# A change to a kernel

A Trainium2 kernel in raw Bass. Each change is traced through the code before it is run; then its result is given, and at the end why.

## The inputs

From the reference program:

~~~python
D_MODEL = 1024
BATCH = 1
SEQ = 1024
DEPTH = 1
MEM_LEN = 256
HEAD_DIM = 64
EPS = 1e-6
N_LRU_HEADS = 6
D_LRU = N_LRU_HEADS * HEAD_DIM
CONV_WIDTH = 4
LRU_C = 8.0
N_SWA_HEADS = 6
N_SWA_KV = 2
SWA_GROUP = N_SWA_HEADS // N_SWA_KV
D_SWA = N_SWA_HEADS * HEAD_DIM
D_SWA_KV = N_SWA_KV * HEAD_DIM
WINDOW = 128
BLOCK = 128
N_MEM_HEADS = 4
D_MEM = N_MEM_HEADS * HEAD_DIM
D_MIX = D_LRU + D_SWA + D_MEM
D_IN = 2 * D_LRU + D_SWA + 2 * D_SWA_KV + D_MEM
N_EXPERTS = 32
TOP_K = 4
D_FF = D_MODEL
SWIGLU_ALPHA = 1.702
SWIGLU_LIMIT = 7.0
MOE_BLOCK = 128
kernel_name = "hymba_style_rglru_swa_sink_mem_moe"
_drawn_inputs = setup_inputs
def setup_inputs(seed: int = 0) -> dict:
    key = jax.random.key(seed)
    ks = jax.random.split(key, 32)
    f32 = jnp.float32
    L = DEPTH
    def nrm(k, shape, scale):
        return jax.random.normal(k, shape, f32) * scale
    def gain(k, shape):
        return 1.0 + 0.05 * jax.random.normal(k, shape, f32)
    u = jax.random.uniform(ks[8], (L, D_LRU), f32, 0.9, 0.999)
    a0 = u ** (1.0 / LRU_C)
    lam = jnp.log(a0) - jnp.log1p(-a0)
    return {
        "x": jax.random.normal(ks[0], (BATCH, SEQ, D_MODEL), f32),
        "mem": jax.random.normal(ks[1], (BATCH, MEM_LEN, D_MODEL), f32),
        "g_mix": gain(ks[2], (L, D_MODEL)),
        "w_in": nrm(ks[3], (L, D_MODEL, D_IN), D_MODEL ** -0.5),
        "conv_w": nrm(ks[4], (L, CONV_WIDTH, D_LRU), CONV_WIDTH ** -0.5),
        "conv_b": nrm(ks[5], (L, D_LRU), 0.02),
        "lru_wa": nrm(ks[6], (L, N_LRU_HEADS, HEAD_DIM, HEAD_DIM), HEAD_DIM ** -0.5),
        "lru_ba": nrm(ks[7], (L, D_LRU), 0.02),
        "lru_wx": nrm(ks[9], (L, N_LRU_HEADS, HEAD_DIM, HEAD_DIM), HEAD_DIM ** -0.5),
        "lru_bx": nrm(ks[10], (L, D_LRU), 0.02),
        "lru_lambda": lam,
        "q_norm_swa": gain(ks[11], (L, HEAD_DIM)),
        "k_norm_swa": gain(ks[12], (L, HEAD_DIM)),
        "swa_sinks": nrm(ks[13], (L, N_SWA_HEADS), 0.5),
        "g_mem": gain(ks[14], (L, D_MODEL)),
        "w_mem_kv": nrm(ks[15], (L, D_MODEL, 2 * D_MEM), D_MODEL ** -0.5),
        "q_norm_mem": gain(ks[16], (L, HEAD_DIM)),
        "k_norm_mem": gain(ks[17], (L, HEAD_DIM)),
        "g_out_lru": gain(ks[18], (L, D_LRU)),
        "g_out_swa": gain(ks[19], (L, D_SWA)),
        "g_out_mem": gain(ks[20], (L, D_MEM)),
        "w_out": nrm(ks[21], (L, D_MIX, D_MODEL), D_MIX ** -0.5),
        "g_ffn": gain(ks[22], (L, D_MODEL)),
        "w_router": nrm(ks[23], (L, D_MODEL, N_EXPERTS), D_MODEL ** -0.5),
        "b_router": nrm(ks[24], (L, N_EXPERTS), 0.01),
        "w1": nrm(ks[25], (L, N_EXPERTS, D_MODEL, 2 * D_FF), D_MODEL ** -0.5),
        "b1": nrm(ks[26], (L, N_EXPERTS, 2 * D_FF), 0.02),
        "w2": nrm(ks[27], (L, N_EXPERTS, D_FF, D_MODEL), D_FF ** -0.5),
        "b2": nrm(ks[28], (L, N_EXPERTS, D_MODEL), 0.02),
    }
def setup_inputs(seed=0):
    import zlib
    import numpy as np
    out = dict(_drawn_inputs(seed))
    spreads = {}
    factors = {'lru_ba': 6.807, 'lru_bx': 3.945, 'swa_sinks': 6.046, 'b1': 6.773, 'b2': 7.801}
    for name, (base, spread) in spreads.items():
        noise = np.random.default_rng([zlib.crc32(name.encode()), seed]).standard_normal(out[name].shape)
        drawn = base * np.exp(spread * noise) if base else spread * noise
        out[name] = __import__('jax').numpy.asarray(drawn.astype(out[name].dtype))
    for name, factor in factors.items():
        out[name] = (out[name] * factor).astype(out[name].dtype)
    return out
~~~

## The kernel

This version passes the check below. Parts that the changes do not touch are left out, as marked.

~~~python
from contextlib import ExitStack
import concourse.bass as bass
from concourse import mybir
F32 = mybir.dt.float32
F32R = mybir.dt.float32r
F16 = mybir.dt.float16
BF16 = mybir.dt.bfloat16
I32 = mybir.dt.int32
U32 = mybir.dt.uint32
ALU = mybir.AluOpType
ACT = mybir.ActivationFunctionType
AX_X = mybir.AxisListType.X
P = 128
D = 1024
S = 1024
NT = S // P
KD = D // P
MEM = 256
DH = 64
NQ = 6
NM = 4
DL = 384
LT = DL // P
# ... lines 24 to 26 left out
HALF = 512
# ... lines 28 to 34 left out
SLOT = 2048
NSLOT = 12
RAW = 6
# ... lines 38 to 41 left out
LRU, GATE, Q, K, V, QM = 0, 3, 6, 9, 10, 11
NCT = 13
# ... lines 44 to 46 left out
C_EPS, C_SP8, C_NSP8 = 52, 53, 56
NVEC = 10 + 8
NPOOLC = 11
NRT = 3
def hymba_layer(nc, x, mem, g_mix, w_in, conv_w, conv_b, lru_wa, lru_ba, lru_wx, lru_bx, lru_lambda,
# ... lines 52 to 54 left out
    with ExitStack() as ctx:
        def sb(name, shape, dt=F32):
            return ctx.enter_context(nc.sbuf_tensor(name, shape, dt))
        def sem(name):
            return ctx.enter_context(nc.semaphore(name))
        ring = sb("ring", [P, RAW * SLOT])
# ... lines 61 to 90 left out
        uT = sb_early("uT", [P, NCT, S])
        xh = sb_early("xh", [P, NT, D])
        wB = ring[:, 0:7168].rearrange("p (k c) -> p k c", k=KD)
        mem_sb = ring[:, 7168:9216].rearrange("p (t d) -> p t d", t=2)
        sqtmp = ring[:, 9216:11264].rearrange("p (i t) -> p i t", i=2)
        band = ring[:, 11264:11776].rearrange("p (i k) -> p i k", i=2)
# ... lines 97 to 99 left out
        lru_tmp = work[:, 0:6144].rearrange("p (i t) -> p i t", i=6)
        scores_sb = ring[:, 0:4608].rearrange("p (b h k) -> p b h k", b=3, h=NQ)
        probsT = ring[:, 4608:6144].rearrange("p (j q) -> p j q", j=12)
        o_sb = ring[:, 6144:6912].rearrange("p (b c) -> p b c", b=2)
        o_sq = ring[:, 11776:12160]
        xs = uT[:, 5:9, :]
        w_mem = uT[:, 9:13, :].rearrange("p a b -> p (a b)").rearrange("p (k c) -> p k c", k=KD)
# ... lines 107 to 119 stand in the diff
        sinkb = sb_early("sinkb", [P, NQ])
        vecs = sb_early("vecs", [P, 64])
        vrow = sb_early("vrow", [NCOL, P])
        def col(i, n=1):
            return vecs[:, i:i + n]
        lamt = sb_early("lamt", [P, 6, LT])
# ... lines 126 to 128 left out
        uflat = uT[:, :, :].rearrange("p a b -> p (a b)")
        xrow = [uT[:, GATE + i, :] for i in range(2)]
        gbc = uT[:, GATE + 2, :]
        xrT = [uT[:, 9 + i, :].rearrange("p (k t) -> p k t", k=KD) for i in range(2)]
# ... lines 133 to 136 left out
        gatesT, b2_sb = uT[:, 11, :], uT[:, 12, :]
        b1_raw = uT[:, 0:2, :].rearrange("p a b -> p (a b)")
        early.close()
        w_hi = [sb(f"w_hi{i}", [P, 4, HALF], F32R) for i in range(SPLIT)]
        w_lo = [sb(f"w_lo{i}", [P, 4, HALF], F32R) for i in range(SPLIT)]
        xg = sb("xg", [P, 2, XW])
        onehot = sb("onehot", [P, NT, PASS], F16)
        iota_s = sb("iota_s", [P, S + PASS], F16)
# ... lines 145 to 147 left out
        limit = sb("limit", [P, HALF // 2, 2])
        for n, tiles in (("xT_hi", xT_hi), ("xT_lo", xT_lo)):
            tiles.append(sb(f"{n}1", [P, KD, P], F32R))
        actT_hi, actT_lo = ([sb(f"{n}{g}", [P, KD, P], F32R) for g in range(2)] for n in ("actT_hi", "actT_lo"))
        sel = sb("sel", [P, P], F32R)
        hm = sb("hm", [P, 2, 2, HALF])
        gel, act = (sb(n, [P, 2, 2, HALF // 2]) for n in ("gel", "act"))
        y = sb("y", [P, 2, D])
        ps = ctx.enter_context(nc.psum_tensor("ps", [P, 8, HALF], F32))
# ... lines 157 to 162 stand in the diff
        gates_out, init_out = sem("gates_out"), sem("init_out")
        pool_const = sem("pool_const")
        dve_const = sem("dve_const")
        pool_step, dve_step = sem("pool_step"), sem("dve_step")
        sq_sum = sem("sq_sum")
        ms_ready = sem("ms_ready")
        rt_ready = sem("rt_ready")
        scaled = sem("scaled")
        tr_done, tr_out = sem("tr_done"), sem("tr_out")
        mkv_done, mkv_out = sem("mkv_done"), sem("mkv_out")
        in_done, in_out = sem("in_done"), sem("in_out")
        conv_done = sem("conv_done")
        gate_mm, gate_act = sem("gate_mm"), sem("gate_act")
        ab_ready, frac_ready, root_ready = sem("ab_ready"), sem("frac_ready"), sem("root_ready")
        gelu_done, ylru, lru_sq, lru_ss = sem("gelu_done"), sem("ylru"), sem("lru_sq"), sem("lru_ss")
        nsq, nss, nroot, normed = sem("nsq"), sem("nss"), sem("nroot"), sem("normed")
        sc_done, sc_out, nmx_ready, exp_done, sink_in, sink_exp = map(
            sem, "sc_done sc_out nmx_ready exp_done sink_in sink_exp".split())
        pt_done, pt_act, pt_dve, pv_done, o_ready, o_ss, yt_done, yt_out = map(
            sem, "pt_done pt_act pt_dve pv_done o_ready o_ss yt_done yt_out".split())
        grp_ms, grp_root, grp_rs = sem("grp_ms"), sem("grp_root"), sem("grp_rs")
        op_done, op_out, h_sq, h_ms, h_root, xr_ready = map(
            sem, "op_done op_out h_sq h_ms h_root xr_ready".split())
        xt_done, xt_out, lg_done, lg_out = map(sem, "xt_done xt_out lg_done lg_out".split())
        ex_in, ex_done, mask_ready, pos_done, gates_ready, gt_done, gt_out, init_mm, init_ready = map(
            sem, "ex_in ex_done mask_ready pos_done gates_ready gt_done gt_out init_mm init_ready".split())
        ptab_ready, ttab_ps, ttab_ready = sem("ptab_ready"), sem("ttab_ps"), sem("ttab_ready")
        slot_in = [sem(f"slot_in{i}") for i in range(RAW)]
        hi_ready = sem("hi_ready")
        raw_done = [sem(f"raw_done{i}") for i in range(RAW)]
        w_used, y_half = sem("w_used"), sem("y_half")
        b1_in, b1_zero, b1_plus, b1_hi, b1_lo, sel_ready = map(sem, "b1_in b1_zero b1_plus b1_hi b1_lo sel_ready".split())
        onehot_ready, ids_done, idx_ready, idxcur_ready, gate_copied = map(
            sem, "onehot_ready ids_done idx_ready idxcur_ready gate_copied".split())
        xg_in = sem("xg_in")
        (scattered, h_free, gel_ready, act_ready, at_done,
         ahi_ready, alo_ready, combined, xgt_done, xhi_ready, xlo_ready) = (
            [sem(f"{n}{g}") for g in range(2)] for n in
            ("scattered h_free gel_ready act_ready at_done "
             "ahi_ready alo_ready combined xgt_done xhi_ready xlo_ready").split())
# ... lines 203 to 210 stand in the diff
        norm_units = [(h, n) for h in range(2) for n, (_, w, _) in enumerate(normt) if h < w // HALF]
        items = [(kind, b) for b in range(NT) for kind in ("swa", "mem")]
        def heads(kind):
            return NQ if kind == "swa" else NM
        def score_banks(kind):
            return [(h, h + 1) for h in range(0, heads(kind), 2)]
# ... lines 217 to 234 left out
        def slot(s):
            return ring[:, (s % RAW) * SLOT:(s % RAW + 1) * SLOT].rearrange("p (k c) -> p k c", k=4)
        vector_rows = [(base, k, 0, P, v[0].rearrange("(k p) -> k p", p=P)) for base, v, k in (
            (C_GMIX, g_mix, KD), (C_GMEM, g_mem, KD), (C_CONVB, conv_b, LT), (C_BA, lru_ba, LT), (C_BX, lru_bx, LT),
            (C_LAM, lru_lambda, LT), (C_GOL, g_out_lru, LT), (C_GOS, g_out_swa, LT), (C_GOM, g_out_mem, 2))]
        vector_rows += [(C_CONVW, 12, 0, P, conv_w[0].rearrange("w (k p) -> (w k) p", p=P))]
        vector_rows += [(base, 1, half * DH, DH, v) for base, v in (
            (C_QS, q_norm_swa), (C_KS, k_norm_swa), (C_QM, q_norm_mem), (C_KM, k_norm_mem)) for half in range(2)]
        assert len(vector_rows) == NVEC
# ... lines 244 to 248 left out
        def _(sp):
            load_vectors(sp, 0)
            sp.dma_start(mem_sb, mem[0].rearrange("(t p) d -> p t d", p=P)).then_inc(mem_in, 16)
            xv = x[0].rearrange("(t p) d -> p t d", p=P)
            sp.dma_start(xh[:, 0:4, :], xv[:, 0:4, :]).then_inc(x_in[0], 16)
# ... lines 254 to 263 stand in the diff
            sp.wait_ge(kz_zero, 5)
            for g in range(2):
# ... lines 266 to 271 stand in the diff
                if s < 8:
                    src = w1v[bass.ds(e, 1), :, 4 * (s % 2):4 * (s % 2) + 4, HALF * (s // 2):HALF * (s // 2) + HALF]
                else:
# ... lines 275 to 281 stand in the diff
            sp.wait_ge(o_ss, len(items))
            for s in range(4):
                load_slot(0, s)
            sp.wait_ge(op_done, 6 * NT)
            sp.wait_ge(padded, 2)
            sp.dma_start(b2_sb[0:E, :], b2[0]).then_inc(b2_in, 16)
            sp.wait_ge(b1_zero, 1)
            for half in range(2):
                sp.dma_start(b1_raw[half * E:(half + 1) * E, :], b1[0]).then_inc(b1_in, 16)
            sp.wait_ge(ttab_ready, 1)
            for s in range(4, RAW):
                load_slot(0, s)
            for i in range(NT):
                sp.wait_ge(init_ready, 2 * i + 2)
                sp.dma_start(out[0, i * P:(i + 1) * P, :], xh[:, i, :]).then_inc(init_out, 16)
            sp.wait_ge(init_out, 16 * NT)
            total = sp.value_load(ttab[0:1, TALL:TALL + 1], min_val=1, max_val=NPASS)
            with sp.Fori(0, total) as p:
                e_now = sp.value_load(ttab[0:1, bass.ds(p + TE, 1)], min_val=0, max_val=E - 1)
                e_next = sp.value_load(ttab[0:1, bass.ds(p + (TE + 1), 1)], min_val=0, max_val=E - 1)
                for s in range(RAW, RAW + NSLOT):
                    sp.wait_ge(raw_done[s % RAW], p * (NSLOT // RAW) + s // RAW)
                    load_slot(e_now if s < NSLOT else e_next, s % NSLOT)
        @block.gpsimd
        def _(po):
# ... lines 307 to 311 left out
            po.memset(gate_w[:, :, :, :], 0.0).then_inc(pool_step, 1)
            po.wait_ge(pool_step, 6)
            po.affine_select(out=ident[:, :], in_=ident[:, :], compare_op=ALU.not_equal, fill=1.0, base=0,
                             pattern=[[-1, P]], channel_multiplier=1).then_inc(pool_const, 1)
            for half in range(2):
                po.wait_ge(pool_const, half + 1)
                po.memset(headcol[half * DH:(half + 1) * DH, NH + half:NH + half + 1], 1.0).then_inc(pool_const, 1)
            po.wait_ge(pool_const, 3)
            po.affine_select(out=band[:, :, P:2 * P], in_=band[:, :, P:2 * P], compare_op=ALU.is_ge, fill=-1e30,
                             base=0, pattern=[[0, 2], [-1, P]], channel_multiplier=1).then_inc(pool_const, 1)
            po.affine_select(out=band[:, 0, 0:P], in_=band[:, 0, 0:P], compare_op=ALU.is_gt, fill=-1e30,
                             base=0, pattern=[[1, P]], channel_multiplier=-1).then_inc(pool_const, 1)
            po.memset(band[:, 1, 0:P], -1e30).then_inc(pool_const, 1)
            po.affine_select(out=tri[:, :], in_=onesb[:, :], compare_op=ALU.is_gt, fill=0.0, base=0,
                             pattern=[[1, P]], channel_multiplier=-1).then_inc(pool_const, 1)
            po.iota(iota_e[:, :], [[1, E]], base=0, channel_multiplier=0,
                    allow_small_or_imprecise_dtypes=True).then_inc(pool_const, 1)
            po.iota(iota_p[:, :], [[0, 1]], base=0, channel_multiplier=1,
                    allow_small_or_imprecise_dtypes=True).then_inc(pool_const, 1)
            po.iota(tokid[:, :], [[P, NT]], base=1, channel_multiplier=1,
                    allow_small_or_imprecise_dtypes=True).then_inc(pool_const, 1)
            for g, w in enumerate((lru_wa, lru_wx)):
                for half in range(2):
                    po.dma_start(gate_w[half * DH:(half + 1) * DH, g, :, half * DH:(half + 1) * DH],
                                 w[0, half::2].rearrange("h i j -> i h j")).then_inc(gw_in, 16)
# ... lines 337 to 359 stand in the diff
            for i in range(NT):
                po.wait_ge(xr_ready, i + 1)
                po.dma_start(xrows[i * P:(i + 1) * P, 0:D], xrow[i % 2]).then_inc(xrow_out[i % 2], 16)
            for i in range(2):
                po.wait_ge(xrow_out[i], 16 * NT // 2)
# ... lines 365 to 370 left out
            po.iota(iota_s[:, :], [[1, S + PASS]], base=0, channel_multiplier=0,
# ... lines 372 to 382 left out
            def gather_x():
                po.wait_ge(zeroed, 2)
                for g in range(2):
                    po.reg_add(last_row, none_reg, S - 1)
# ... lines 387 to 395 left out
            with po.Fori(0, total) as p:
# ... lines 397 to 399 left out
                def body(groups):
                    po.tensor_tensor(idx_cur[:, :], idx_next[:, :], no_index[:, :], ALU.add).then_inc(idxcur_ready, 1)
# ... lines 402 to 407 left out
                    for g in groups:
                        po.wait_ge(combined[g], before[g] * 2 + 4)
                        po.reg_add(last_row, none_reg, S - 1)
                        po.indirect_dma_start(out=out[0], out_offset=by_index(idx_cur, g), in_=y[:, g, :],
                                              in_offset=None, bounds_check=last_row, oob_is_err=False,
                                              compute_op=ALU.add).then_inc(scattered[g], 16)
# ... lines 414 to 421 left out
        def _(act_e):
            load_vectors(act_e, 1)
            def root_of_mean(n):
                a, b = ((0, 2), (2, 6), (6, 10))[n]
                act_e.wait_ge(ms_ready, n + 1)
                act_e.activation(st[:, 32 + a:32 + b], st[:, 16 + a:16 + b], ACT.Sqrt).then_inc(rt_ready, 1)
            act_e.wait_ge(mem_in, 16)
            for t in range(2):
                if t:
                    act_e.wait_ge(sq_sum, 1)
                act_e.activation(sqscr, mem_sb[:, t, :], ACT.Square, accum_out=st[:, t:t + 1]).then_inc(sq_sum, 1)
            root_of_mean(0)
            act_e.wait_ge(lam_in, 1)
            act_e.activation(lamt[:, 1, :], lamt[:, 1, :], ACT.Exp).then_inc(lam_exp, 1)
            for h in range(2):
                act_e.wait_ge(x_in[h], 16)
                for t in range(4):
                    i = 4 * h + t
                    act_e.wait_ge(sq_sum, i + 2)
                    act_e.activation(sqscr, xh[:, i, :], ACT.Square,
                                     accum_out=st[:, 2 + i:3 + i]).then_inc(sq_sum, 1)
# ... lines 443 to 447 left out
            def take_unit(i):
                h, c = units[i]
                act_e.wait_ge(in_done, i + 1)
                if i == 0:
                    act_e.wait_ge(sq_sum, 10)
                act_e.activation(uT[:, c, h * HALF:(h + 1) * HALF], ps[:, i % 4, :], ACT.Copy).then_inc(in_out, 1)
            def lru_gates(c):
                for g, bias in ((0, C_BA), (1, C_BX)):
# ... lines 456 to 492 stand in the diff
                act_e.wait_ge(nmx_ready, j + 1)
                if j >= 3:
                    act_e.wait_ge(o_ready, j - 2)
                for h in range(nh):
                    act_e.activation(scores_sb[:, j % 3, h, :], scores_sb[:, j % 3, h, :], ACT.Exp,
                                     bias=nmx[j % 3][:, h:h + 1],
                                     accum_out=row_sums[j % 3][:, h:h + 1]).then_inc(exp_done, 1)
                if kind == "swa":
                    act_e.wait_ge(sink_in, b + 1)
                    act_e.activation(sinkx[b % 2], sinkx[b % 2], ACT.Exp).then_inc(sink_exp, 1)
# ... lines 503 to 510 left out
            def take_o(j):
                kind, b = items[j]
                w = heads(kind) * DH
# ... lines 514 to 528 left out
            act_e.activation(grp[:, 0:24], grp[:, 0:24], ACT.Sqrt).then_inc(grp_root, 1)
            for i in range(NT):
# ... lines 531 to 533 left out
                act_e.activation(sqtmp[:, 0, :], xh[:, i, :], ACT.Square, accum_out=st[:, i:i + 1]).then_inc(h_sq, 1)
                act_e.wait_ge(h_ms, i + 1)
                act_e.activation(st[:, 16 + i:17 + i], st[:, 8 + i:9 + i], ACT.Sqrt).then_inc(h_root, 1)
# ... lines 537 to 543 left out
            act_e.activation(ex[:, :, :], ex[:, :, :], ACT.Exp).then_inc(ex_done, 1)
            for i in range(2):
                act_e.wait_ge(gt_done, 4 * i + 4)
                act_e.wait_ge(padded, 2)
                act_e.activation(gatesT[0:E, i * HALF:(i + 1) * HALF], ps[0:E, i, :], ACT.Copy).then_inc(gt_out, 1)
# ... lines 549 to 567 left out
            with act_e.Fori(0, total) as p:
# ... lines 569 to 573 left out
                def body(groups):
# ... lines 575 to 594 left out
                    def combine(b):
# ... lines 596 to 601 left out
                        for g in groups:
                            act_e.activation(y[:, g, b * HALF:(b + 1) * HALF], ps[:, y_bank(groups, g, b), :], ACT.Copy,
                                             scale=gate_cur[:, g:g + 1]).then_inc(combined[g], 1)
# ... lines 605 to 628 left out
        def _(pe):
            pe.wait_ge(pool_const, 1)
# ... lines 631 to 639 left out
            pe.wait_ge(scaled, 1)
# ... lines 641 to 647 left out
            def x_transposes(h):
                pe.wait_ge(scaled, 2 + h)
# ... lines 650 to 668 left out
            def unit(i):
                h, c = units[i]
                if i < 4:
                    pe.wait_ge(mkv_out, i + 1)
                else:
                    pe.wait_ge(in_out, i - 3)
                pe.wait_ge(tr_out, 4 + 8 * (h + 1))
                if c < 6:
                    pe.wait_ge(wA_in[c // 3], 16)
                    w = wA[:, :, c * P:(c + 1) * P]
                else:
                    pe.wait_ge(wB_in[{K: 0, V: 0, Q: 1, Q + 1: 1, Q + 2: 1}.get(c, 2)], 16)
                    w = wB[:, :, (c - 6) * P:(c - 5) * P]
                if c == V:
                    for t in range(4):
                        for k in range(KD):
                            m = pe.matmul(ps[:, i % 4, t * P:(t + 1) * P], xnT[:, k, (4 * h + t) * P:(4 * h + t + 1) * P],
                                          w[:, k, :], start=k == 0, stop=k == KD - 1)
                else:
                    for k in range(KD):
                        m = pe.matmul(ps[:, i % 4, :], w[:, k, :], xnT[:, k, h * HALF:(h + 1) * HALF],
                                      start=k == 0, stop=k == KD - 1)
                m.then_inc(in_done, 1)
            def gate_products(c):
                pe.wait_ge(conv_done, c + 1)
                pe.wait_ge(gw_in, 64)
                if c == 0:
                    pe.wait_ge(tr_out, 20)
                else:
# ... lines 698 to 726 stand in the diff
                kind, b = items[j]
                for k, hs in enumerate(score_banks(kind)):
                    u = scb[j] + k
                    if u >= 4:
                        pe.wait_ge(sc_out, u - 3)
                    for n, h in enumerate(hs):
                        lo = P if kind == "swa" and b == 0 else 0
                        if kind == "swa":
                            qs = uT[:, Q + h // 2, b * P:(b + 1) * P]
                            keys = kz[h // 3][h % 2][:, (b - 1) * P + lo:(b + 1) * P]
                        else:
                            qs = uT[:, QM + h // 2, b * P:(b + 1) * P]
                            keys = kmz[:, h, :]
# ... lines 740 to 755 left out
            def values(j):
# ... lines 757 to 761 left out
                for h in range(heads(kind)):
                    parts = [1] if kind == "swa" and b == 0 else [0, 1]
                    for part in parts:
                        if kind == "swa":
                            v = uT[:, V, (b - 1 + part) * P + (h // 3) * DH:(b - 1 + part) * P + (h // 3 + 1) * DH]
                        else:
                            v = vm[:, part, h * DH:(h + 1) * DH]
                        m = pe.matmul(ps[:, 6, h * DH:(h + 1) * DH], probsT[:, 2 * h + part, :], v,
# ... lines 770 to 789 left out
            pe.wait_ge(lru_sq, LT)
# ... lines 791 to 797 left out
            pe.wait_ge(lru_gained, LT)
# ... lines 799 to 990 left out
        def _(dve):
# ... lines 992 to 999 left out
            lam = col(C_LAM, LT)
# ... lines 1001 to 1004 left out
            for n, (a, b) in enumerate(((0, 2), (2, 6), (6, 10))):
                dve.wait_ge(sq_sum, b)
                dve.tensor_scalar(st[:, 16 + a:16 + b], st[:, a:b], 1.0 / D, EPS, ALU.mult, ALU.add).then_inc(ms_ready, 1)
# ... lines 1008 to 1011 left out
                for t in range(a, b):
                    if t < 2:
                        m = dve.tensor_scalar(ms[:, t, :], mem_sb[:, t, :], st[:, 16 + t:17 + t], None, ALU.mult)
                    else:
                        m = dve.tensor_scalar(xs[:, (t - 2) % 4, :], xh[:, t - 2, :], st[:, 16 + t:17 + t], None, ALU.mult)
                m.then_inc(scaled, 1)
                if n == 0:
                    for k in range(0, KD, 2):
                        dve.wait_ge(tr_done, k // 2 + 1)
                        for kk in range(2):
                            m = dve.tensor_scalar(memT_v[:, k + kk, :], ps[:, 4 + (k // 2) % 4, kk * MEM:(kk + 1) * MEM],
                                                  col(C_GMEM + k + kk), None, ALU.mult)
                        m.then_inc(tr_out, 1)
                else:
                    h = n - 1
                    for k in range(KD):
                        u = 4 + 8 * h + k
                        dve.wait_ge(tr_done, u + 1)
                        dve.tensor_scalar(xnT[:, k, h * HALF:(h + 1) * HALF], ps[:, 4 + u % 4, :], col(C_GMIX + k), None,
                                          ALU.mult).then_inc(tr_out, 1)
            dve.wait_ge(lam_exp, 1)
            link(dve.tensor_scalar(L[2], L[1], 2.0, None, ALU.add))
# ... lines 1034 to 1036 left out
            link(dve.tensor_scalar(L[4], L[3], 1.0 / 17, 1.0 / 15, ALU.mult, ALU.add))
            for d in (13, 11, 9, 7, 5, 3, 1):
                link(dve.tensor_tensor(L[4], L[4], L[3], ALU.mult))
                link(dve.tensor_scalar(L[4], L[4], 1.0 / d, None, ALU.add))
            link(dve.scalar_tensor_tensor(out=L[4], in0=L[4], scalar=2.0, in1=L[2], op0=ALU.mult, op1=ALU.mult))
            link(dve.scalar_tensor_tensor(out=L[4], in0=L[0], scalar=0.0, in1=L[4], op0=ALU.max, op1=ALU.add))
# ... lines 1043 to 1052 stand in the diff
                                                 in1=xc[:, back:S], op0=ALU.mult, op1=ALU.add)
# ... lines 1054 to 1074 stand in the diff
                               rroot[0:NH, h * HALF:(h + 1) * HALF]).then_inc(rroot_ready, 1)
            for u, (h, n) in enumerate(norm_units):
# ... lines 1077 to 1083 stand in the diff
                                                     in1=ps[r, 4 + u % 4, :].rearrange("p (a b) -> p a b", a=2),
                                                     op0=ALU.mult, op1=ALU.mult)
                    m.then_inc(normed, 1)
                else:
# ... lines 1088 to 1093 stand in the diff
            link(dve.tensor_scalar(st[:, 88:94], sinkb[:, :], -1.0, None, ALU.mult))
            def softmax_in(j):
                kind, b = items[j]
                nh = heads(kind)
                sc = scores_sb[:, j % 3, 0:nh, :]
                for k, hs in enumerate(score_banks(kind)):
                    n = len(hs)
                    dve.wait_ge(sc_done, scb[j] + k + 1)
                    if j == 0 and k == 0:
                        dve.wait_ge(in_done, len(units))
# ... lines 1104 to 1107 left out
                    if kind == "swa":
# ... lines 1109 to 1113 left out
                        dve.scalar_tensor_tensor(out=dst, in0=src, scalar=scale, in1=mk,
                                                 op0=ALU.mult, op1=ALU.add).then_inc(sc_out, 1)
                    else:
                        dve.tensor_scalar(dst, src, scale, None, ALU.mult).then_inc(sc_out, 1)
# ... lines 1118 to 1120 left out
                if kind == "swa":
# ... lines 1122 to 1124 left out
                    dve.tensor_tensor(sinkx[b % 2], mx, sinkb[:, :], ALU.add).then_inc(sink_in, 1)
                else:
                    dve.tensor_scalar(mx, mx, -1.0, None, ALU.mult).then_inc(nmx_ready, 1)
            def softmax_out(j):
# ... lines 1129 to 1132 left out
                if kind == "swa":
                    dve.wait_ge(sink_exp, b + 1)
                    link(dve.tensor_tensor(sums, sums, sinkx[b % 2], ALU.add))
# ... lines 1136 to 1140 left out
            def normalise(j):
# ... lines 1142 to 1148 left out
                dve.tensor_tensor(o_sb[:, j % 2, 0:nh * DH].rearrange("p (h d) -> p h d", h=nh),
                                  ps[:, 6, 0:nh * DH].rearrange("p (h d) -> p h d", h=nh),
                                  sums.rearrange("p (h a) -> p h a", a=1).to_broadcast([P, nh, DH]),
                                  ALU.mult).then_inc(o_ready, 1)
            def take_y(j):
                kind, b = items[j]
                dve.wait_ge(yt_done, j + 1)
                base, g = (Q, C_GOS) if kind == "swa" else (QM, C_GOM)
                for t in range(heads(kind) // 2):
                    dve.tensor_scalar(uT[:, base + t, b * P:(b + 1) * P], ps[:, 7, t * P:(t + 1) * P], col(g + t), None,
                                      ALU.mult).then_inc(yt_out, 1)
            softmax_in(0)
            softmax_in(1)
            for j in range(len(items)):
# ... lines 1163 to 1172 stand in the diff
            dve.wait_ge(o_ss, len(items))
            dve.wait_ge(lru_ss, 1)
            link(dve.tensor_scalar(grp[:, 0:8], ps[:, 0, 0:NT], 1.0 / DL, EPS, ALU.mult, ALU.add))
            sso = st[:, 96:112].rearrange("p (b two) -> p two b", two=2)
            link(dve.tensor_scalar(grp[:, 8:16], sso[:, 0, :], 1.0 / DL, EPS, ALU.mult, ALU.add))
            dve.tensor_scalar(grp[:, 16:24], sso[:, 1, :], 1.0 / (NM * DH), EPS, ALU.mult, ALU.add).then_inc(grp_ms, 1)
# ... lines 1179 to 1184 stand in the diff
                        dve.wait_ge(op_done, n + 1)
                        if g:
                            dve.wait_ge(op_out, n - 1)
                        hh = xh[:, i, half * HALF:(half + 1) * HALF]
                        dve.scalar_tensor_tensor(out=hh, in0=ps[:, 2 * g + half, :], scalar=grp[:, 8 * g + i:8 * g + i + 1],
                                                 in1=hh, op0=ALU.mult, op1=ALU.add).then_inc(op_out, 1)
            def ffn_norm(i):
                dve.wait_ge(h_sq, i + 1)
                dve.tensor_scalar(st[:, 8 + i:9 + i], st[:, i:i + 1], 1.0 / D, EPS, ALU.mult, ALU.add).then_inc(h_ms, 1)
# ... lines 1194 to 1198 left out
                dve.scalar_tensor_tensor(out=xrow[i % 2], in0=xh[:, i, :], scalar=st[:, 24 + i:25 + i], in1=gbc,
                                         op0=ALU.mult, op1=ALU.mult).then_inc(xr_ready, 1)
            def take_logits(i):
                dve.wait_ge(lg_done, i + 1)
                dve.tensor_tensor(lg[:, i, :], ps[:, 7, 0:E], b_rt[:, :], ALU.add).then_inc(lg_out, 1)
# ... lines 1204 to 1222 left out
            for k in range(1, TOPK):
                link(dve.tensor_tensor(tmpe[:, :, :], ie, idxf[:, :, k:k + 1].to_broadcast([P, NT, E]), ALU.is_equal))
                link(dve.tensor_tensor(mask[:, :, :], mask[:, :, :], tmpe[:, :, :], ALU.add))
# ... lines 1226 to 1228 left out
            link(dve.tensor_reduce(st[:, 0:NT], gates[:, :, :], AX_X, ALU.add))
# ... lines 1230 to 1234 left out
            link(dve.scalar_tensor_tensor(out=posm[:, :, :], in0=ps[:, 2, 0:NT * E].rearrange("p (t e) -> p t e", t=NT),
                                          scalar=1.0, in1=mask[:, :, :], op0=ALU.add, op1=ALU.mult))
            link(dve.tensor_scalar(posm[:, :, :], posm[:, :, :], -1.0, None, ALU.add))
            link(dve.tensor_copy(cnt[:, :], ps[:, 3, 0:E]))
            link(dve.tensor_scalar(npass[:, :], cnt[:, :], 0.0, None, ALU.is_gt))
            for j in range(1, MAXPART):
                link(dve.scalar_tensor_tensor(out=npass[:, :], in0=cnt[:, :], scalar=float(j * PASS), in1=npass[:, :],
                                              op0=ALU.is_gt, op1=ALU.add))
# ... lines 1243 to 1274 left out
            def make_idx(n, bank):
# ... lines 1276 to 1278 left out
                dve.scalar_tensor_tensor(out=idx_next[:, :], in0=ps[:, bank, 0:2], scalar=-1.0, in1=pad[:, :],
                                         op0=ALU.add, op1=ALU.add).then_inc(idx_ready, 1)
# ... lines 1281 to 1296 left out
            dve.tensor_scalar(odd, odd, 1.0, None, ALU.add).then_inc(b1_plus, 1)
            for u in range(2 * NT):
# ... lines 1299 to 1301 left out
                dve.tensor_tensor(hh, ps[:, 2 + u % 2, :], hh, ALU.add).then_inc(init_ready, 1)
# ... lines 1303 to 1310 left out
            with dve.Fori(0, total) as p:
# ... lines 1312 to 1318 left out
                def body(groups):
# ... lines 1320 to 1351 left out
                    def select_expert():
                        dve.tensor_tensor(sel[:, :], ident[:, bass.ds(e, 1)].to_broadcast([P, P]),
                                          ident[:, bass.ds(e + E, 1)].to_broadcast([P, P]), ALU.add).then_inc(sel_ready, 1)
# ... lines 1355 to 1413 left out
~~~

## The check

Each version is built for the chip and then run in the instruction-level simulator with its race detector on. The run must end, and the outputs must be finite and agree with the reference within bounds. A version can fail by a data race, a semaphore race, a deadlock, NaN or inf, wrong values, a read of memory that it has not written, or a refusal by the build. The simulator fills memory that was never written with NaN and refuses most reads of bytes that still belong to an earlier tile.

## Change 1, to the kernel above

~~~diff
--- before.py
+++ after.py
@@ -107,13 +107,14 @@
         ms = uT[:, 3:5, :]
         sqscr = uT[:, 0, :]
         memT_v = uT[:, 1:3, :].rearrange("p a b -> p (a b)").rearrange("p (k t) -> p k t", k=KD)
-        kz = [[ring[:, 7168 + g * S:7168 + (g + 1) * S], lru_tmp[:, 2 * g, :]] for g in range(2)]
-        kmz = lru_tmp[:, 1, :].rearrange("p (h m) -> p h m", h=NM)
+        kz = [[lru_tmp[:, 1, :], lru_tmp[:, 0, :]], [ring[:, 8192:9216], lru_tmp[:, 2, :]]]
+        kmz = ring[:, 7168:8192].rearrange("p (h m) -> p h m", h=NM)
+        lru_s = xh[:, 0:6, :]
         ones = sb_early("ones", [P, P])
         NH = 14
         headcol = sb_early("headcol", [P, 2 * NH])
-        headrow = ring[:, 6144:7040].rearrange("p (a b) -> p a b", a=NH)
-        rroot = ring[:, 4608:5632]
+        headrow = xh[:, 7, 0:NH * DH].rearrange("p (a b) -> p a b", a=NH)
+        rroot = xh[:, 6, :]
         gate_w = sb_early("gate_w", [P, 2, LT, P])
         w_rt = sb_early("w_rt", [P, KD, E])
         b_rt = sb_early("b_rt", [P, E])
@@ -157,6 +158,8 @@
         mem_in, w_mem_in, vec_in, rt_in, wout_in, kz_in, b2_in, gbc_in = map(
             sem, "mem_in w_mem_in vec_in rt_in wout_in kz_in b2_in gbc_in".split())
         x_in = [sem(f"x_in{i}") for i in range(2)]
+        x_again = [sem(f"x_again{i}") for i in range(2)]
+        scanned = sem("scanned")
         wA_in = [sem(f"wA_in{i}") for i in range(2)]
         wB_in = [sem(f"wB_in{i}") for i in range(3)]
         xrow_out = [sem(f"xrow_out{i}") for i in range(2)]
@@ -203,8 +206,8 @@
         vec_ps, vec_ready, lam_in, lam_exp, gw_in, rroot_ready, spread, lru_gained, kz_zero, padded = map(
             sem, "vec_ps vec_ready lam_in lam_exp gw_in rroot_ready spread lru_gained kz_zero padded".split())
         zeroed, moe_step = sem("zeroed"), sem("moe_step")
-        units = [(h, c) for h in range(2) for c in range(6)]
-        units += [(h, c) for c in (K, V) for h in range(2)] + [(h, c) for c in (Q, Q + 1, Q + 2, QM, QM + 1) for h in range(2)]
+        units = [(h, LRU + c) for h in range(2) for c in range(LT)]
+        units += [(h, c) for c in (K, Q, Q + 1, Q + 2, QM, QM + 1, GATE, GATE + 1, GATE + 2, V) for h in range(2)]
         upos = {u: i for i, u in enumerate(units)}
         normt = [(uT[:, K, :], S, C_KS), (km[:, :, :].rearrange("p a b -> p (a b)"), 2 * MEM, C_KM)]
         normt += [(uT[:, Q + i, :], S, C_QS) for i in range(3)] + [(uT[:, QM + i, :], S, C_QM) for i in range(2)]
@@ -254,10 +257,12 @@
             sp.dma_start(w_mem, w_mem_kv[0].rearrange("(k p) c -> p k c", p=P)).then_inc(w_mem_in, 16)
             sp.dma_start(xh[:, 4:8, :], xv[:, 4:8, :]).then_inc(x_in[1], 16)
             wv = w_in[0].rearrange("(k p) c -> p k c", p=P)
-            for i in range(2):
+            def load_wA(i):
                 sp.dma_start(wA[:, :, i * DL:(i + 1) * DL], wv[:, :, i * DL:(i + 1) * DL]).then_inc(wA_in[i], 16)
+            load_wA(0)
             for i, (a, b) in enumerate(((384, 640), (0, 384), (640, 896))):
                 sp.dma_start(wB[:, :, a:b], wv[:, :, 768 + a:768 + b]).then_inc(wB_in[i], 16)
+            load_wA(1)
             sp.wait_ge(in_done, len(units))
             sp.dma_start(w_out_sb, w_out[0].rearrange("(k p) c -> p k c", p=P)).then_inc(wout_in, 16)
             sp.wait_ge(normed, norm_units.index((1, 0)) + 1)
@@ -266,6 +271,10 @@
                 for half in range(2):
                     sp.dma_start(kz[g][half][half * DH:(half + 1) * DH, :],
                                  uT[g * DH:(g + 1) * DH, K, :]).then_inc(kz_in, 16)
+            sp.wait_ge(spread, len(norm_units))
+            sp.wait_ge(scanned, LT)
+            for i in range(2):
+                sp.dma_start(xh[:, 4 * i:4 * i + 4, :], xv[:, 4 * i:4 * i + 4, :]).then_inc(x_again[i], 16)
             w1v = w1[0].rearrange("e (k p) c -> e p k c", p=P)
             w2v = w2[0].rearrange("e (k p) c -> e p k c", p=P)
             def load_slot(e, s):
@@ -275,7 +284,7 @@
                     src = w2v[bass.ds(e, 1), :, 2 * (s - 8):2 * (s - 8) + 2, :]
                 dst = slot(s) if s < 8 else slot(s).rearrange("p (k b) c -> p k (b c)", k=2)
                 sp.dma_start(dst, src.rearrange("o p k c -> (o p) k c")).then_inc(slot_in[s % RAW], 16)
-            sp.wait_ge(ylru, 2 * LT)
+            sp.wait_ge(ylru, LT)
             sp.dma_start(gbc, g_ffn.to_broadcast([P, D])).then_inc(gbc_in, 16)
             sp.wait_ge(lru_ss, 1)
             sp.wait_ge(yt_out, ytc[-1])
@@ -337,23 +346,21 @@
             po.dma_start(b_rt[:, :], b_router.to_broadcast([P, E])).then_inc(rt_in, 16)
             po.dma_start(sinkb[:, :], swa_sinks.to_broadcast([P, NQ])).then_inc(rt_in, 16)
             po.dma_start(w_rt[:, :, :], w_router[0].rearrange("(k p) c -> p k c", p=P)).then_inc(rt_in, 16)
-            po.wait_ge(in_done, len(units))
+            po.wait_ge(scaled, 3)
+            po.wait_ge(sq_sum, 10)
             po.memset(rroot, 1.0).then_inc(pool_step, 1)
             po.memset(headrow[:, :, :], 0.0).then_inc(pool_step, 1)
             po.wait_ge(pool_step, 8)
             po.affine_select(out=headrow[:, :, :], in_=headrow[:, :, :], compare_op=ALU.not_equal, fill=1.0, base=0,
                              pattern=[[-1, NH], [0, DH]], channel_multiplier=1).then_inc(pool_const, 1)
-            po.memset(kz[0][0], 0.0).then_inc(kz_zero, 1)
+            po.memset(kmz[:, :, :], 0.0).then_inc(kz_zero, 1)
             po.memset(kz[1][0], 0.0).then_inc(kz_zero, 1)
-            po.wait_ge(ylru, 2 * LT)
-            po.memset(kz[0][1], 0.0).then_inc(kz_zero, 1)
-            po.memset(kz[1][1], 0.0).then_inc(kz_zero, 1)
-            po.memset(kmz[:, :, :], 0.0).then_inc(kz_zero, 1)
+            po.wait_ge(in_done, upos[(1, GATE + 2)] + 1)
+            for t in (kz[0][0], kz[0][1], kz[1][1]):
+                po.memset(t, 0.0).then_inc(kz_zero, 1)
             for c in range(LT):
                 u = uT[:, LRU + c, :]
-                po.wait_ge(ylru, 2 * c + 2)
-                if c == 0:
-                    po.wait_ge(ylru, 2 * LT)
+                po.wait_ge(ylru, c + 1)
                 po.tensor_tensor(lru_tmp[:, 3 + c, :], u, u, ALU.mult).then_inc(lru_sq, 1)
                 po.wait_ge(lru_sq, c + 1)
                 po.tensor_scalar(u, u, col(C_GOL + c), None, ALU.mult).then_inc(lru_gained, 1)
@@ -456,37 +463,46 @@
                     for h in range(2):
                         act_e.wait_ge(gate_mm, 4 * c + 2 * g + h + 1)
                         if c and g == 0 and h == 0:
-                            act_e.wait_ge(ylru, 2 * c)
-                        act_e.activation(lru_tmp[:, 1 + g, h * HALF:(h + 1) * HALF], ps[:, 4 + 2 * g + h, :], ACT.Sigmoid,
+                            act_e.wait_ge(scanned, c)
+                        act_e.activation(lru_s[:, 1 + g, h * HALF:(h + 1) * HALF], ps[:, 4 + 2 * g + h, :], ACT.Sigmoid,
                                          bias=col(bias + c)).then_inc(gate_act, 1)
                 act_e.wait_ge(gate_act, 4 * c + 2)
-                act_e.activation(lru_tmp[:, 3, :], lru_tmp[:, 1, :], ACT.Tanh, scale=col(C_SP8 + c)).then_inc(ab_ready, 1)
-                act_e.activation(lru_tmp[:, 4, :], lru_tmp[:, 1, :], ACT.Exp, scale=col(C_NSP8 + c)).then_inc(ab_ready, 1)
+                act_e.activation(lru_s[:, 3, :], lru_s[:, 1, :], ACT.Tanh, scale=col(C_SP8 + c)).then_inc(ab_ready, 1)
+                act_e.activation(lru_s[:, 4, :], lru_s[:, 1, :], ACT.Exp, scale=col(C_NSP8 + c)).then_inc(ab_ready, 1)
                 act_e.wait_ge(frac_ready, c + 1)
-                act_e.activation(lru_tmp[:, 3, :], lru_tmp[:, 3, :], ACT.Sqrt).then_inc(root_ready, 1)
-                act_e.wait_ge(in_out, upos[(1, GATE + c)] + 1)
-                act_e.activation(uT[:, GATE + c, :], uT[:, GATE + c, :], ACT.Gelu_apprx_tanh).then_inc(gelu_done, 1)
-            nA = 12
-            for i in range(nA):
-                take_unit(i)
-            act_e.wait_ge(dve_const, 1)
-            left = list(range(nA, len(units)))
-            for c in range(LT):
-                for i in left[5 * c:5 * c + 5]:
-                    take_unit(i)
-                lru_gates(c)
-            assert not left[15:]
-            for n, (t, w, g) in enumerate(normt):
-                if n == 0:
+                act_e.activation(lru_s[:, 3, :], lru_s[:, 3, :], ACT.Sqrt).then_inc(root_ready, 1)
+            def norm_square(n):
+                t, w, g = normt[n]
+                if n == 1:
                     act_e.wait_ge(mkv_out, 4)
-                    act_e.wait_ge(in_out, len(units))
+                else:
+                    act_e.wait_ge(in_out, upos[(1, (K, None, Q, Q + 1, Q + 2, QM, QM + 1)[n])] + 1)
                 if n >= 2:
                     act_e.wait_ge(nss, n - 1)
                 act_e.activation(sqtmp[:, n % 2, 0:w], t, ACT.Square).then_inc(nsq, 1)
+            for i in range(8):
+                take_unit(i)
+            act_e.wait_ge(dve_const, 1)
+            for c in range(LT):
+                lru_gates(c)
+                for i in range(8 + 3 * c, 11 + 3 * c):
+                    take_unit(i)
+            norm_square(0)
+            norm_square(1)
+            for i in range(17, 22):
+                take_unit(i)
+                norm_square(i - 15)
+            take_unit(22)
             for h in range(2):
                 act_e.wait_ge(nss, len(normt))
                 act_e.activation(rroot[0:NH, h * HALF:(h + 1) * HALF], ps[0:NH, 4 + h, :],
                                  ACT.Sqrt, bias=col(C_EPS)[0:NH], scale=1.0 / DH).then_inc(nroot, 1)
+            take_unit(23)
+            for c in range(LT):
+                act_e.wait_ge(in_out, upos[(1, GATE + c)] + 1)
+                act_e.activation(uT[:, GATE + c, :], uT[:, GATE + c, :], ACT.Gelu_apprx_tanh).then_inc(gelu_done, 1)
+            take_unit(24)
+            take_unit(25)
             def exps(j):
                 kind, b = items[j]
                 nh = heads(kind)
@@ -698,29 +714,44 @@
                     pe.wait_ge(gate_act, 4 * c)
                 for g in range(2):
                     for h in range(2):
-                        pe.matmul(ps[:, 4 + 2 * g + h, :], gate_w[:, g, c, :], lru_tmp[:, 0, h * HALF:(h + 1) * HALF],
+                        pe.matmul(ps[:, 4 + 2 * g + h, :], gate_w[:, g, c, :], lru_s[:, 0, h * HALF:(h + 1) * HALF],
                                   start=True, stop=True).then_inc(gate_mm, 1)
-            for i in range(12):
-                unit(i)
-            for c in range(LT):
-                for i in range(12 + 5 * c, min(12 + 5 * c + 5, len(units))):
-                    unit(i)
-                gate_products(c)
-            pe.wait_ge(pool_const, NPOOLC)
-            pe.wait_ge(gate_act, 4 * LT)
-            for n, (t, w, g) in enumerate(normt):
+            def norm_sum(n):
+                t, w, g = normt[n]
+                if n == 0:
+                    pe.wait_ge(pool_const, NPOOLC)
+                    pe.wait_ge(gate_act, 4 * LT)
                 pe.wait_ge(nsq, n + 1)
                 for h in range(w // HALF):
                     m = pe.matmul(ps[0:NH, 4 + h, :], headcol[:, NH - 2 * n:2 * NH - 2 * n],
                                   sqtmp[:, n % 2, h * HALF:(h + 1) * HALF],
                                   start=n == 0, stop=n == len(normt) - 1)
                 m.then_inc(nss, 1)
-            for u, (h, n) in enumerate(norm_units):
+            def norm_spread(u):
+                h, n = norm_units[u]
                 pe.wait_ge(rroot_ready, h + 1)
                 if u >= 4:
                     pe.wait_ge(normed, u - 3)
                 pe.matmul(ps[:, 4 + u % 4, :], headrow[:, 2 * n:2 * n + 2, :].rearrange("p a b -> p (a b)"),
                           rroot[:, h * HALF:(h + 1) * HALF], start=True, stop=True).then_inc(spread, 1)
+            for i in range(8):
+                unit(i)
+            for c in range(LT):
+                gate_products(c)
+                for i in range(8 + 3 * c, 11 + 3 * c):
+                    unit(i)
+            for n in range(len(normt)):
+                norm_sum(n)
+                unit(17 + n)
+            for u in range(4):
+                norm_spread(u)
+            unit(24)
+            for u in range(4, 8):
+                norm_spread(u)
+            unit(25)
+            for u in range(8, len(norm_units)):
+                norm_spread(u)
+            pe.wait_ge(in_out, len(units))
             pe.wait_ge(normed, len(norm_units))
             pe.wait_ge(kz_in, 64)
             def scores(j):
@@ -1043,10 +1074,14 @@
             dve.tensor_scalar(col(C_NSP8, LT), L[4], -8.0, None, ALU.mult)
             dve.tensor_scalar(col(C_SP8, LT), L[4], 8.0, None, ALU.mult).then_inc(dve_const, 1)
             for c in range(LT):
-                u, xc = uT[:, LRU + c, :], lru_tmp[:, 0, :]
+                u, xc = uT[:, LRU + c, :], lru_s[:, 0, :]
                 dve.wait_ge(in_out, upos[(1, LRU + c)] + 1)
                 if c == 0:
-                    dve.wait_ge(in_done, 12)
+                    dve.wait_ge(scaled, 3)
+                    dve.wait_ge(sq_sum, 10)
+                else:
+                    dve.wait_ge(scanned, c)
+                    dve.wait_ge(gate_mm, 4 * c)
                 link(dve.tensor_scalar(xc, u, col(C_CONVW + 9 + c), col(C_CONVB + c), ALU.mult, ALU.add))
                 for back in (1, 2, 3):
                     m = dve.scalar_tensor_tensor(out=xc[:, back:S], in0=u[:, 0:S - back], scalar=col(C_CONVW + 3 * (3 - back) + c),
@@ -1054,21 +1089,18 @@
                     if back < 3:
                         link(m)
                 m.then_inc(conv_done, 1)
-                t, a, w = lru_tmp[:, 3, :], lru_tmp[:, 4, :], lru_tmp[:, 5, :]
+                t, a, w = lru_s[:, 3, :], lru_s[:, 4, :], lru_s[:, 5, :]
                 dve.wait_ge(ab_ready, 2 * c + 2)
                 link(dve.tensor_tensor(w, a, a, ALU.mult))
                 dve.scalar_tensor_tensor(out=t, in0=w, scalar=1.0, in1=t, op0=ALU.add, op1=ALU.mult).then_inc(frac_ready, 1)
-                ix = lru_tmp[:, 2, :]
+                ix = lru_s[:, 2, :]
                 dve.wait_ge(gate_act, 4 * c + 4)
                 dve.wait_ge(conv_done, c + 1)
                 link(dve.tensor_tensor(ix, ix, xc, ALU.mult))
                 dve.wait_ge(root_ready, c + 1)
                 link(dve.tensor_tensor(ix, ix, t, ALU.mult))
                 dve.wait_ge(ab_ready, 2 * c + 2)
-                dve.tensor_tensor_scan(u, lru_tmp[:, 4, :], ix, 0.0, ALU.mult, ALU.add).then_inc(ylru, 1)
-                dve.wait_ge(ylru, 2 * c + 1)
-                dve.wait_ge(gelu_done, c + 1)
-                dve.tensor_tensor(u, u, uT[:, GATE + c, :], ALU.mult).then_inc(ylru, 1)
+                dve.tensor_tensor_scan(u, lru_s[:, 4, :], ix, 0.0, ALU.mult, ALU.add).then_inc(scanned, 1)
             dve.wait_ge(nroot, 2)
             for h in range(2):
                 dve.reciprocal(rroot[0:NH, h * HALF:(h + 1) * HALF],
@@ -1077,7 +1109,7 @@
                 t, w, g = normt[n]
                 dve.wait_ge(spread, u + 1)
                 if n == 1:
-                    dve.wait_ge(kz_zero, 5)
+                    dve.wait_ge(kz_zero, 1)
                     for o in (0, 1):
                         r = slice(o * DH, (o + 1) * DH)
                         m = dve.scalar_tensor_tensor(out=kmz[r, o::2, :], in0=km[r, :, :], scalar=col(g)[r],
@@ -1088,6 +1120,11 @@
                     th = t[:, h * HALF:(h + 1) * HALF]
                     dve.scalar_tensor_tensor(out=th, in0=th, scalar=col(g), in1=ps[:, 4 + u % 4, :],
                                              op0=ALU.mult, op1=ALU.mult).then_inc(normed, 1)
+            for c in range(LT):
+                u = uT[:, LRU + c, :]
+                dve.wait_ge(scanned, c + 1)
+                dve.wait_ge(gelu_done, c + 1)
+                dve.tensor_tensor(u, u, uT[:, GATE + c, :], ALU.mult).then_inc(ylru, 1)
             scale = DH ** -0.5
             dve.wait_ge(rt_in, 16 * NRT)
             dve.wait_ge(pool_const, NPOOLC)
@@ -1163,10 +1200,10 @@
                 if j:
                     normalise(j - 1)
                 softmax_out(j)
+                if j >= 2:
+                    take_y(j - 2)
                 if j + 2 < len(items):
                     softmax_in(j + 2)
-                if j >= 2:
-                    take_y(j - 2)
             normalise(len(items) - 1)
             for j in (-2, -1):
                 take_y(len(items) + j)
@@ -1179,6 +1216,8 @@
             dve.wait_ge(grp_root, 1)
             link(dve.reciprocal(grp[:, 0:24], grp[:, 0:24]))
             def residual(i):
+                if i % 4 == 0:
+                    dve.wait_ge(x_again[i // 4], 16)
                 for g in range(3):
                     for half in range(2):
                         n = 6 * i + 2 * g + half
~~~

### Trace

1. Hunks in order.
   - Aliases: `kz`, `kmz`, `headrow` and `rroot` move; new `lru_s = xh[:, 0:6, :]`; `rroot` is `xh[:, 6]`, `headrow` is in `xh[:, 7]`.
   - Semaphores: `x_again[0..1]` and `scanned` are added.
   - `units`: reordered, still 26.
   - SP: `load_wA(1)` goes after wB; x is reloaded into `xh`; `ylru` target 2*LT becomes LT.
   - Pool: memsets and their waits move.
   - ACT: gates use `lru_s`; `norm_square` is interleaved with units; gelu is split off.
   - PE: gate products, norm sums and spreads are interleaved with units; new `in_out` wait.
   - DVE: convolution and scan on `lru_s`, gating moved after the norms, kmz waits `kz_zero` 1.
   - DVE attention: `take_y` moves before `softmax_in`. `residual` waits `x_again`.

2. Unit numbers. LRU h0 is 0-2, LRU h1 is 3-5, K 6-7, Q 8-13, QM 14-17, GATE 18-23, V 24-25. PE issues 0-7, then 8-10, 11-13 and 14-16 after the three gate products, 17-23 after the seven norm sums, then 24 and 25. ACT takes 0-7, 8-10, 11-13, 14-16, 17-21, 22, 23, 24, 25. Both cover all 26 once, in order, so counts on `in_done` and `in_out` mean what `upos` says.

3. Can the gate phase deadlock? `gate_products(0)` needs `conv_done` 1; DVE needs `in_out` 4, which ACT gives by taking units 0-3. ACT then does `lru_gates(0)`. PE units 8, 9, 10 need `in_out` 5, 6, 7, already given. `gate_products(1)` needs `conv_done` 2 and `gate_act` 4; DVE's second convolution follows its first scan and needs `scanned` 1, `gate_mm` 4. Unit 11 needs `in_out` 8; units 12 and 13 need 9 and 10, which ACT gives right after `lru_gates(0)`. Units 14-16 need 11-13, taken after `lru_gates(1)`. No cycle.

4. The norm phase. `norm_sum(0)` needs `nsq` 1: ACT squares K after taking unit 16. Unit 17 needs `in_out` 14, given. `norm_square(2)` needs `in_out` 10 and `nss` 1; `norm_square(6)` needs `in_out` 18 and `nss` 5, given by `norm_sum(4)`. `norm_sum(6)` needs `nsq` 7, which follows take 21. Unit 22 needs `in_out` 19, unit 23 needs 20. ACT then waits `nss` 7, which precedes unit 23 on PE. Unit 24 needs 21 and unit 25 needs 22; ACT's take 22 does not depend on the spreads. The spreads need `rroot_ready`, set after `nroot` 2. The chain ends.

5. PSUM banks. Units use 0-3; gates 4-7; norm sums 4 and 5 after `gate_act` 12; spreads 4-7 after `rroot_ready`, hence after ACT has read banks 4 and 5. Could an interleaved unit's `start` wipe the open norm sum? The Trainium skill, on PSUM, limits the clearing to the output's own bank and quadrants, and units stay out of banks 4 and 5. Scores reuse low banks only after `pe.wait_ge(in_out, len(units))`, which also covers the late V copies.

6. `lru_s` over x. DVE's first write waits `scaled` 3 and `sq_sum` 10: both readers of `xh` (the scaling and the eight squares) have finished. ACT's first write to `lru_s[1]` follows `gate_mm`, which follows `conv_done`. Rewrites: xc waits `gate_mm` 4*c and `scanned` c; ACT waits `scanned` c before overwriting slots 1 to 4. Slot 5 is DVE only. Every slot is written before its first read.

7. `rroot` and `headrow`. Pool waits `scaled` 3 and `sq_sum` 10, memsets both, waits `pool_step` 8, then the select raises `pool_const` to 11 = `NPOOLC`. PE waits that before `norm_sum(0)`, so ACT's write of `rroot`, behind `nss` 7, follows the memset.

8. Does the x reload hit live data? SP waits `spread` 13 and `scanned` 3. There are 7 + 6 = 13 norm units, so PE has finished with slots 6 and 7; the last scan follows the ACT and PE uses of slots 0-5. `residual` waits `x_again[0]` at i = 0 and `x_again[1]` at i = 4, each from one DMA of 16.

9. `kmz` at ring 7168:8192 and `kz[1][0]` at 8192:9216 replace mem_sb. Its scaling and squares are inside `scaled` 3 and `sq_sum` 10. wB ends at 7168 and sqtmp starts at 9216. Is `kz_zero` 1 surely the kmz memset? Both memsets are on Pool; the Trainium skill's GPSIMD page lets cores run ahead, yet an instruction completes only when all eight cores have done their part, so kz[1][0]'s increment cannot precede kmz's. DVE's rows are then safe.

10. The other three `kz` go in `lru_tmp` 0-2, at `work[:, 0:3072]`. The layout of wA and xnT is left out. wA holds 8*768 = 6144 words, the size of `lru_tmp`, and the old wait `in_done, 12` released `lru_tmp` exactly when the wA units ended while later units still read xnT. Now the last wA unit is 23 and Pool waits `in_done` 24; V uses wB and xnT only. That fits, though the placement itself is unseen.

11. K copies: SP waits `in_done` 26, `normed` 8 (the index of (1, 0) is 7) and `kz_zero` 5. Pool's five increments need no SP progress past there. Previously DVE waited for all five; now 1, so no ring forms.

12. uT aliases. Unit 6 now writes uT 9 over w_mem early, and units 8-13 write 6-8 over xs. The mkv matmuls precede unit 0 on PE, and units 3-5 wait `tr_out` 20, so both are finished with; PE matmuls complete in order.

13. Moved gating. DVE multiplies after the norms with `scanned` c+1 and `gelu_done` c+1; ACT's gelu needs only its own take 23. Pool waits `ylru` c+1, and its `lru_tmp[3+c]` writes come after `in_done` 24. gbc over GATE+2 waits `ylru` LT = 3, all three multiplies. A `ylru` wait in left-out lines cannot be seen.

14. scores_sb over wB: `softmax_in(0)` waits `in_done` 26. Slot loads over kmz wait `o_ss` 16, after the last scores.

15. `take_y(j-2)` before `softmax_in(j+2)`: could PE need `sc_out` from item j+2 before its y transpose of j-2? Scores of j+2 hold at most three units, and the last needs `sc_out` only from items before j+2. Only scores of j+3 placed ahead of that transpose would block. The PE loop is left out; nothing printed suggests so deep a lead.

16. Weighing. No printed line yields a race, deadlock or stale read. The riskiest access is the reload of `xh` over the LRU temporaries, `rroot` and `headrow`, closed by `sp.wait_ge(spread, len(norm_units))` and `sp.wait_ge(scanned, LT)`. Remaining doubt lies in the hidden attention loop on PE and the hidden `work` layout. The forecast is that the version passes.

Verdict before the run: it passes the check (chance of passing: 85 in 100).

### Result

The version passed the check. It also gave the right result on a Trainium2 chip.

## Why change 1 passed

A near version failed with a data race:

~~~text
PsumBankConflict: PSUM bank conflict (core 0): PE WRITE(ps) and the earlier Activation READ(ps) both use PSUM bank 0, partitions 0-31, and nothing orders them: the earlier instruction is Activation instruction #85 and engine PE is only synchronized with Activation instructions through #80.
Prior Instruction I-635 : ACT Activation wait:S[in_done]>=25 out=[dt.float32@uT_set+10240:[[13312, 128], [1, 512]]] in=[dt.float32@ps_set:[[4096, 128], [1, 512]], 0, 1, 0] func=ActivationFunctionType.Copy  update:S[in_out]++1
[cut]
~~~

From that version to this one:

~~~diff
--- before.py
+++ after.py
@@ -752,4 +752,5 @@
             for u in range(8, len(norm_units)):
                 norm_spread(u)
+            pe.wait_ge(in_out, len(units))
             pe.wait_ge(normed, len(norm_units))
             pe.wait_ge(kz_in, 64)
~~~

The place most easily broken is the reuse of the projection banks by attention. This version moves both V copies to the end of ACT's order: `take_unit(24)` and `take_unit(25)` follow the two Sqrt writes of `rroot` and the gelus. Unit 24 sits in bank 0 (24 % 4). PE's wait on `normed` reaches ACT only through `nroot`, before those copies. `kz_in` rests on `in_done`, which says that PE has written the unit, not that ACT has read it. Only `pe.wait_ge(in_out, len(units))` holds PE until all 26 copies have completed.

The near version differs by that line alone. Its message names a PE write and an ACT read of bank 0; the read waits for `in_done` 25 and writes uT at 10240, row 10 = V, so it is unit 24. PE was ordered through ACT #80; counting back from #85 over three gelus and take 23, #80 is likely the second Sqrt. The PE write is likely the first score product, whose bank line is left out.

In the old order all copies preceded the norm squares, so `normed` covered them. The rule is in the message; the Trainium skill's PSUM page says that the hardware does not arbitrate such an overlap. The near version on a chip: not run.

The trace in hindsight. The forecast was right. Step 5 decided it: it quotes the line whose removal produces the bank 0 conflict and ties it to the late V copies; step 16 nevertheless calls the `xh` reload the riskiest access.

One false detail, in step 3: "Units 14-16 need 11-13, taken after `lru_gates(1)`". Count 11 is reached by takes 8-10, right after `lru_gates(0)`; only 12 and 13 follow `lru_gates(1)`. The absence of a cycle stands.

Steps 10, 12, 13 and 15 rest in part on left-out lines: the placement of `wA` and `xnT`, the mkv products' place on PE, other `ylru` waits, and PE's attention loop. The pass settles those doubts for this checker.

To carry over. When PSUM evacuations are moved later on their engine, check that the next writer of each bank waits for the count of evacuations, since waits that earlier covered them through another chain, or a count of products, may no longer do so.
